# A change to a kernel

A Trainium2 kernel in raw Bass. Each change is traced through the code before it is run; then its result is given, and at the end why.

## The inputs

From the reference program:

~~~python
D_MODEL = 1024
BATCH = 1
SEQ = 256
DEPTH = 1
HEAD_DIM = 64
N_HEADS = 4
BRANCH_W = N_HEADS * HEAD_DIM
N_BRANCH = 4
Q_BLOCK = 128
CMP_BLOCK = 32
SEL_BLOCK = 64
SEL_TOPK = 16
NSA_WINDOW = 512
SWA_WINDOW = 128
SWA_KV_HEADS = 2
RET_CHUNK = 128
RMS_EPS = 1e-6
LN_EPS = 1e-5
NEG_INF = -1e30
TINY = 1e-30
FORCED_SCORE = 1e4
IN_WIDTHS = (
    BRANCH_W, 6 * HEAD_DIM, 3 * N_HEADS, BRANCH_W,
    BRANCH_W, SWA_KV_HEADS * HEAD_DIM, SWA_KV_HEADS * HEAD_DIM, BRANCH_W,
    BRANCH_W, BRANCH_W, BRANCH_W, BRANCH_W,
    BRANCH_W, BRANCH_W, BRANCH_W, BRANCH_W,
)
IN_W = sum(IN_WIDTHS)
IN_OFFSETS = tuple(int(v) for v in np.cumsum(IN_WIDTHS)[:-1])
DEPTH_2 = 2
N_A_LAYERS = DEPTH_2 // 2
N_B_LAYERS = DEPTH_2 - N_A_LAYERS
CONV_WIDTH = 31
DIFF_HEADS = 8
DIFF_HEAD_DIM = 64
DIFF_V_DIM = 2 * DIFF_HEAD_DIM
ROT_DIM = DIFF_HEAD_DIM // 4
ROPE_THETA = 500000.0
MEM_TOKENS = 256
MEM_HEADS = 4
MEM_HEAD_DIM = D_MODEL // MEM_HEADS
SUBLN_EPS = 1e-5
def setup_inputs(seed=0):
    out = dict(first_inputs(seed))
    for name, value in second_inputs(seed + 1).items():
        if name != "x":
            out[name + "_2"] = value
    return out
def setup_inputs(seed=0):
    import zlib
    import numpy as np
    out = dict(_drawn_inputs(seed))
    spreads = {}
    factors = {'b_ada': 3.063,
     'norm_g': 3.098,
     'cmp_pos': 8.0,
     'sink': 8.0,
     'norm_mix_2': 3.468,
     'norm_mem_2': 8.0,
     'norm_ffn_2': 3.117,
     'norm_final_2': 2.963,
     'conv_b_pw1_2': 5.93,
     'conv_ln_g_2': 2.907,
     'conv_ln_b_2': 5.5,
     'conv_b_pw2_2': 3.209,
     'kv_norm_2': 4.857,
     'diff_lambda_k1_2': 4.685,
     'diff_lambda_k2_2': 5.248,
     'diff_subln_g_2': 6.195}
    for name, (base, spread) in spreads.items():
        noise = np.random.default_rng([zlib.crc32(name.encode()), seed]).standard_normal(out[name].shape)
        drawn = base * np.exp(spread * noise) if base else spread * noise
        out[name] = jnp.asarray(drawn.astype(out[name].dtype))
    for name, factor in factors.items():
        out[name] = (out[name] * factor).astype(out[name].dtype)
    return out
~~~

## The kernel

This version passes the check below. Parts that the changes do not touch are left out, as marked.

~~~python
from contextlib import ExitStack
import numpy as np
import concourse.bass as bass
from concourse import mybir
F32 = mybir.dt.float32
F32R = mybir.dt.float32r
I32 = mybir.dt.int32
ALU = mybir.AluOpType
ACT = mybir.ActivationFunctionType
AX = mybir.AxisListType
P = 128
D = 1024
S = 256
NT = S // P
KT = D // P
HD = 64
NH = 4
BW = NH * HD
CMP = 32
NC = S // CMP
TAPS = 31
# ... lines 22 to 27 left out
CK, CN = 4, 512
# ... lines 29 to 56 left out
    first = np.zeros((P, FIRST_W), np.float32)
# ... lines 58 to 71 left out
    rows = np.arange(NH * NC)[:, None] // NC
    first[:NH * NC, 3712:3968] = rows == (np.arange(BW)[None, :] // HD)
    return common, first
ORDER = (3, 2, 1, 0)
def chunks(w, tiles, cols):
    view = w.rearrange("(k p) n -> p k n", p=P)
    return [([(view[:, f:min(f + CK, tiles), c:c + n], n) for c, n in cols], min(CK, tiles - f), None) for f in range(0, tiles, CK)]
def modulation(ada, name, n):
    at = ("shift", "scale", "gate").index(name) * D + n * CN
    return [(pieces, nk, (name, n, f)) for f, (pieces, nk, _) in zip(range(0, KT, CK), chunks(ada, KT, [(at, CN)]))]
def weight_plan(w):
    plan = []
    def add(m, *blocks, tiles=KT):
        for cols in blocks:
            plan.extend(chunks(m, tiles, cols))
    def square(m):
        for f in range(0, KT, CK):
            for c in range(0, D, CN):
                plan.append(chunks(m, KT, [(c, CN)])[f // CK])
    def even(m, tiles=KT):
# ... lines 92 to 98 stand in the diff
        plan.extend(part + [gate.pop(0)])
    add(w_in, [(W_A_KV + 3 * HD, HD), (W_A_KV + 5 * HD, HD + 3 * NH + BW)], [(W_A_Q, BW + 3 * HD), (W_A_KV + 4 * HD, HD)])
    for i in ORDER:
        gates, branches = ([[(m, tiles, c)] for c in range(0, D, CN)] for m, tiles in ((w["w_merge"][0, i], KT), (w["w_br"][0, i], BW // P)))
        for group in ([gates[0] + gates[1], branches[0] + branches[1]] if i == ORDER[-1] else [gates[0] + branches[0], gates[1] + branches[1]]):
            for m, tiles, c in group:
                add(m, [(c, CN)], tiles=tiles)
    add(w["mem_w_k_2"][0], [(0, CN)])
    square(w["w_out"][0])
    add(w["mem_w_k_2"][0], [(CN, CN)])
    pw1 = w["conv_w_pw1_2"][0]
    add(pw1, *[[(c, S), (D + c, S)] for c in range(0, D, S)])
    def memory(layer):
        even(w["mem_w_k_2"][layer])
        even(w["mem_w_v_2"][layer])
    def memory_use(layer):
        even(w["mem_w_q_2"][layer])
        square(w["mem_w_o_2"][layer])
    def feed(layer):
        g, u, d = w["ffn_w_gate_2"][layer], w["ffn_w_up_2"][layer], w["ffn_w_down_2"][layer]
        for f in range(2):
            plan.extend(chunks(m, KT, [(0, CN)])[f] for m in (g, u))
# ... lines 121 to 125 left out
        for f in range(0, KT, CK):
            plan.append(([(gv[:, f:f + CK, c:FF], FF - c), (uv[:, f:f + CK, c:FF], FF - c)], CK, None))
# ... lines 128 to 139 left out
    return plan
# ... lines 141 to 150 left out
        self.k, self.name, self.eng = k, name, eng
        self.n, self.met, self.last, self.chunk, self.logs = 0, {}, None, 0, False
    def tells(self, sem, *events):
        self.n += 1
        self.last = At(self.name, self.n, sem, self.k.counted(sem, 1))
        self.mark(*events)
        return self.k.sem(sem), 1
# ... lines 158 to 162 left out
    def wait_ge(self, *events):
        if self.k.dry:
            return
        for e in events:
            at = self.k.told[e] if isinstance(e, (str, tuple)) else e
            if at is not None and self.met.get(at.line, 0) < at.n:
                self.eng.wait_ge(self.k.sem(at.sem), at.value)
                self.met[at.line] = at.n
# ... lines 171 to 173 left out
    def take(self, key):
        if key not in self.at:
            self.at[key] = len(self.keys)
            self.keys.append(key)
        return self.of(key)
    def of(self, key):
        return self.tensors[self.at.get(key, 0) % len(self.tensors)]
    def free(self, key):
        return ("free", self.name, key)
    def before(self, key):
        i = self.at.get(key, 0) - len(self.tensors)
        return self.free(self.keys[i]) if i >= 0 else None
class Operand:
    def __init__(self, name, parts, before=None):
        self.name, (self.high, self.low, *parts), self.before = name, parts, before
# ... lines 189 to 193 left out
    def free(self, chunk):
        return ("taken", self.before, chunk) if self.before else None
class Kernel:
    N_RAW, N_SPLIT = 4, 3
    def __init__(self, nc, ctx, w, out):
        self.nc, self.ctx, self.w, self.out = nc, ctx, w, out
        self.told, self.sems, self.dry = {}, {}, True
        self.plan = weight_plan(w)
        self.split = [i for i, (_, _, into) in enumerate(self.plan) if into is None]
        self.whole_weights = {into: i for i, (_, _, into) in enumerate(self.plan) if into}
# ... lines 204 to 217 left out
    def pair(self, name, tiles, n=S, at=None):
        step = 4 * tiles * n
        return tuple(self.sb(f"{name}_{part}", [P, tiles, n], F32R, None if at is None else at + i * step)[:, :, :]
                     for i, part in enumerate(("high", "low")))
# ... lines 222 to 252 left out
        self.pe, self.vec, self.act, self.pool, self.sp = (
            Lane(self, name, eng) for name, eng in zip(("pe", "vec", "act", "pool", "sp"), engines))
    def layout(self):
# ... lines 256 to 268 left out
        self.H_first, self.H_merged, self.H_conv, self.H_ln, self.H_kv, self.H_q, self.H_att = (
            ops[name] for name in ("first", "merged", "conv", "ln", "kv", "q", "att"))
        self.H_mem, self.H_ffn = ([ops[f"{name}{layer}"] for layer in range(2)] for name in ("mem", "ffn"))
        self.w_raw = [self.sb(f"w_raw{i}", [P, CK * CN]) for i in range(self.N_RAW)]
# ... lines 273 to 279 left out
        self.two_roots, self.neg_lam, self.c_silu = self.stat("two roots", 2 * NT), self.stat("neg lambda", 1), self.stat("c silu", KT)
# ... lines 281 to 284 left out
        self.product = Ring("product", [bank(f"product{i}") for i in range(4)])
        self.small = Ring("small", [bank(f"small{i}") for i in range(4)])
# ... lines 287 to 299 left out
    def layout_condition(self):
# ... lines 301 to 304 left out
        self.sums_of = {"scale": self.gains[0], "shift": self.gains[1], "gate": self.gate}
# ... lines 306 to 389 left out
def alternate(*gens):
    gens = list(gens)
    while gens:
        for gen in list(gens):
            said = next(gen, "end")
            while said == "piece":
                yield said
                said = next(gen, "end")
            if said == "end":
                gens.remove(gen)
            else:
                yield said
def chain(*gens):
    for g in gens:
        yield from g
def chunk_view(k, t, i):
    pieces, nk, _ = k.plan[i]
    n = sum(n for _, n in pieces)
    return t[:, 0:nk * n].rearrange("p (k n) -> p k n", k=nk)
def act_split(k, n):
    if n < len(k.split):
        i, j = k.split[n], n % k.N_SPLIT
        k.act.wait_ge(("weights", i), ("multiplied", n - k.N_SPLIT) if n >= k.N_SPLIT else None)
        k.act.eng.activation(chunk_view(k, k.w_high[j], i), chunk_view(k, k.w_raw[i % k.N_RAW], i), ACT.Copy).then_inc(
            *k.act.tells("weights_high", ("weights high", i)))
def vec_split(k, n):
    if n < len(k.split):
        i, j = k.split[n], n % k.N_SPLIT
        raw, high, low = (chunk_view(k, t, i) for t in (k.w_raw[i % k.N_RAW], k.w_high[j], k.w_low[j]))
        k.vec.wait_ge(("weights high", i), ("weights", i), ("multiplied", n - k.N_SPLIT) if n >= k.N_SPLIT else None)
# ... lines 420 to 430 stand in the diff
            V.eng.tensor_scalar(total, raw[:, j, :], number, None, ALU.mult).then_inc(*V.tells("modulations"))
        else:
            V.eng.scalar_tensor_tensor(total, raw[:, j, :], number, total, ALU.mult, ALU.add).then_inc(
                *V.tells("modulations", (name, n), ("weights low", i)))
def act_chunk(k):
    i = k.act.chunk
    k.act.chunk += 1
    act_split(k, i + k.N_SPLIT - 1)
def vec_chunk(k):
    i = k.vec.chunk
    k.vec.chunk += 1
    vec_split(k, i + k.N_SPLIT - 1)
def pe_block(k, key, x, tiles, items, order=None, inside={}, early={}):
    pe = k.pe
    for b in range(1 + max(i[0] for i in items)):
        k.product.take((key, b))
    if order is None:
        order = [(first, items) for first in range(0, tiles, CK)]
    else:
        order = [(first, [i for i in items if i[0] in mine]) for first, mine in order]
    started = set()
    for step, (first, part) in enumerate(order):
        i = pe.chunk
        pe.chunk += 1
        high, low = (chunk_view(k, t[i % k.N_SPLIT], k.split[i]) for t in (k.w_high, k.w_low))
        pe.wait_ge(("weights low", k.split[i]), x.ready(first // CK))
        n = 0
        for b, off, t, col, w in part:
            bank = k.product.of((key, b))
            if b not in started:
                pe.wait_ge(k.product.before((key, b)))
            for j, kt in enumerate(range(first, min(first + CK, tiles))):
                for xs, ws in ((x.low, high), (x.high, low), (x.high, high)):
                    if t is None:
                        a, r, wide = ws[:, j, col:col + P], xs[:, kt, :], S
                    else:
                        a, r, wide = xs[:, kt, t * P:(t + 1) * P], ws[:, j, col:col + w], w
                    mm = pe.eng.matmul(bank[:, off:off + wide], a, r, start=b not in started, stop=True, skip_group_check=True)
                    started.add(b)
                    n += 1
                    if (step, n) in early:
                        mm.then_inc(*pe.tells("products", early[step, n]))
                    if (step, n) in inside:
                        inside[step, n]()
        mm.then_inc(*pe.tells("products", ("products", key, step), ("products", key), ("multiplied", i), x.taken(first // CK)))
        yield step
def tokens(w=CN):
    return [(t, 0, t, 0, w) for t in range(NT)]
FEATURES = [(i // 2, S * (i % 2), None, P * i, P) for i in range(CK)]
def pe_apart(k, key, ring, x):
# ... lines 481 to 483 left out
    for step, first in enumerate(range(0, KT, CK)):
        i = pe.chunk
        pe.chunk += 1
        high, low = (chunk_view(k, t[i % k.N_SPLIT], k.split[i]) for t in (k.w_high, k.w_low))
        pe.wait_ge(("weights low", k.split[i]), x.ready(step))
        for b in range(CK):
# ... lines 490 to 492 left out
            for j in range(CK):
                pe.eng.matmul(bank[:, :].rearrange("p (i n) -> p i n", n=S), high[:, j, column], x.parts[:, :, first + j, :], start=first + j == 0,
                              stop=True, skip_group_check=True)
                mm = pe.eng.matmul(bank[:, 0:S], low[:, j, column], x.high[:, first + j, :], start=False, stop=True, skip_group_check=True)
            if step:
                mm.then_inc(*pe.tells("products", ("products", key, b), ("multiplied", i), x.taken(step)))
        if not step:
            mm.then_inc(*pe.tells("products", ("multiplied", i), x.taken(step)))
        yield step
def pe_columns(k, key, x, tiles, inside={}, early={}):
    return pe_block(k, key, x, tiles, tokens(), None, inside, early)
def pe_square(k, key, x, inside={}):
    return pe_block(k, key, x, KT, [(2 * n + t, 0, t, 0, CN) for n in range(2) for t in range(NT)],
                    [(first, (2 * n, 2 * n + 1)) for first in range(0, KT, CK) for n in range(2)], inside)
def pe_turn(k, key, src, cols, *ready):
    bank = k.small.take(key)
# ... lines 509 to 512 left out
def turned_views(k, key, x, tile0, t, n=CK):
    at = slice(tile0, tile0 + n)
    hi, lo = (v[:, at, t * P:(t + 1) * P] for v in (x.high, x.low))
    return hi, lo, k.small.of(key)[:, 0:P * n].rearrange("p (k n) -> p k n", n=P)
def act_turn(k, key, x, tile0, t, n=CK, scale=1.0):
    hi, _, ps = turned_views(k, key, x, tile0, t, n)
    k.act.wait_ge(x.free(tile0 // CK), ("turned", key))
    k.act.eng.activation(hi, ps, ACT.Copy, scale=scale).then_inc(*k.act.tells("operand_high", ("operand high", key)))
def vec_turn(k, key, x, tile0, t, n=CK, scale=None):
    hi, lo, ps = turned_views(k, key, x, tile0, t, n)
    k.vec.wait_ge(x.free(tile0 // CK), ("turned", key), ("operand high", key))
    if scale is None:
        low = k.vec.eng.tensor_tensor(lo, ps, hi.bitcast(F32), ALU.subtract)
    else:
        low = k.vec.eng.scalar_tensor_tensor(lo, ps, scale, hi.bitcast(F32), ALU.mult, ALU.subtract)
    low.then_inc(*k.vec.tells("operand_low", x.ready(tile0 // CK), k.small.free(key)))
def pool_row(k, sem, dst, vector, *events):
    k.pool.eng.dma_start(dst, vector.rearrange("(a n) -> a n", a=1).broadcast_to((P, vector.shape[0]))).then_inc(*k.landed(sem, *events))
def pool_inverse_root(k, key, sums, width, eps, ready, scale=1.0):
# ... lines 532 to 540 left out
class Norm:
    def __init__(self, k, name, x=None, of=None):
        self.k, self.name, self.x, self.of = k, name, x, of or name
# ... lines 544 to 566 left out
        k, key = self.k, (self.name, n, b)
        bank = k.small.take(key)
# ... lines 569 to 576 left out
    def turned(self, n, b):
        for j in range(2):
            f = CK * n + 2 * b + j
            yield self.x.high[:, f, :], self.x.low[:, f, :], self.k.small.of((self.name, n, b))[:, j * S:(j + 1) * S], self.k.vcol[self.name][:, f:f + 1]
# ... lines 581 to 591 left out
        V = self.k.vec
# ... lines 593 to 599 left out
def pe_add_to_x(k, key, x, norm, inside={}):
    for _ in pe_square(k, key, x, {**inside, **norm.pe_behind(3, 0, WIDE_PLACES)}):
# ... lines 602 to 620 left out
def vec_add(k, bank, done, norm, n, t, scale=None, *ready):
    V, x, ps = k.vec, k.X[:, t, n * CN:(n + 1) * CN], k.product.of(bank)[:, :]
    V.wait_ge(done, *ready)
    if scale is None:
        add = V.eng.tensor_tensor(x, x, ps, ALU.add)
    else:
        add = V.eng.scalar_tensor_tensor(x, ps, scale, x, ALU.mult, ALU.add)
    add.then_inc(*V.tells("x_sums", ("x", norm.name, n, t), k.product.free(bank)))
ROWS = {"norm_g": 0, "shift": KT, "scale": 2 * KT}
def pool_condition(k):
    w, g = k.w, k.pool
    for name, vector in (("norm_g", w["norm_g"][0]), ("shift", w["b_ada"][0, 0:D]), ("scale", w["b_ada"][0, D:2 * D])):
        g.eng.dma_start(k.cond_rows[ROWS[name]:ROWS[name] + KT, :], vector.rearrange("(k p) -> k p", p=P)).then_inc(*k.landed("load_rows", "condition rows"))
    g.eng.memset(k.gate[:, :], 0.0).then_inc(*g.tells("pool_steps"))
    g.wait_ge(g.last)
    g.eng.dma_start(k.gate[0:1, :], w["b_ada"][0:1, 2 * D:3 * D]).then_inc(*k.landed("load_gate_bias", "gate bias"))
    pool_inverse_root(k, "first", k.stat(("sums", "first"), NT), D, RMS_EPS, "first squares")
    at = 0
    for source, row, n in VECTORS.values():
        vector = w[source] if row is None else w[source][row]
        g.eng.dma_start(k.vector_rows[at:at + n, :], vector.rearrange("(k p) -> k p", p=P)).then_inc(*k.landed("load_vectors", "vectors"))
        at += n
    g.ended("condition")
    g.wait_ge(*k.all_ended("condition"))
def pe_columns_of(k, name, n):
    key, at = ("columns", n), CK * ("scale", "shift").index(name)
    bank = k.product.take(key)
    k.pe.wait_ge((name, n), "common", None if at else k.product.before(key))
    for j in range(CK):
# ... lines 650 to 655 stand in the diff
        k.pe.wait_ge("scaled x", k.small.before(("x", n, b)))
        for j in range(2):
            for t in range(NT):
                c = (CK * n + 2 * b + j) * P
                tr = k.pe.eng.transpose(bank[:, j * S + t * P:j * S + (t + 1) * P], k.scaled_x[:, t, c:c + P], k.ident)
        tr.then_inc(*k.pe.tells("turned", ("x turned", n, b)))
def pe_condition(k):
    pe, tr = k.pe, k.pe.eng.transpose
    pe.wait_ge("common", "c row")
    tr(k.small.take("c")[:, 0:KT], k.c_row[:, :], k.ident[0:KT, 0:KT]).then_inc(*pe.tells("turned", "c turned"))
    pe.wait_ge("condition rows")
    tr(k.small.take("condition")[:, 0:3 * KT], k.cond_rows[:, :], k.ident[0:3 * KT, 0:3 * KT]).then_inc(*pe.tells("turned", "condition turned"))
    pe_columns_of(k, "scale", 0)
# ... lines 669 to 675 stand in the diff
    for b in range(2):
        for j in range(2):
            f = 2 * b + j
            A.wait_ge(("x turned", n, b), ("columns copied", n), ("whole free", n))
            A.eng.activation(k.whole[:, f, :], k.small.of(("x", n, b))[:, S * j:S * (j + 1)], ACT.Identity, scale=columns[:, f:f + 1],
                             bias=columns[:, CK + f:CK + f + 1]).then_inc(*A.tells("whole", k.small.free(("x", n, b))))
        at = slice(CK * n + 2 * b, CK * n + 2 * b + 2)
        A.wait_ge(A.last)
        A.eng.activation(k.H_first.high[:, at, :], k.whole[:, 2 * b:2 * b + 2, :], ACT.Copy).then_inc(*A.tells("operand_high", ("first high", n, b)))
def act_condition(k):
    A = k.act
    A.wait_ge("c turned")
    A.eng.activation(k.c_silu, k.small.of("c")[:, 0:KT], ACT.Silu).then_inc(*A.tells("c_silu", "c silu", k.small.free("c")))
    sums = k.stat(("sums", "first"), NT)
    for t in range(NT):
        A.wait_ge("x loaded")
        A.eng.activation(k.scaled_x[:, t, :], k.X[:, t, :], ACT.Square, accum_out=sums[:, t:t + 1]).then_inc(*A.tells("squares", "first squares"))
    for t in range(NT):
        A.wait_ge(A.last, ("root", "first"))
# ... lines 695 to 701 left out
def vec_first_columns(k, n):
    V, columns, ps = k.vec, k.stat(("columns", n), 2 * CK), k.product.of(("columns", n))
    at = slice(CK * n, CK * (n + 1))
    gain, bias, scale = (k.cond_cols[:, ROWS[name]:ROWS[name] + KT][:, at] for name in ("norm_g", "shift", "scale"))
    V.wait_ge(V.last, ("columns", n))
    V.eng.tensor_tensor(columns[:, 0:CK], ps[:, 0:CK], scale, ALU.add).then_inc(*V.tells("vec_steps"))
    V.eng.tensor_tensor(columns[:, CK:2 * CK], ps[:, CK:2 * CK], bias, ALU.add).then_inc(*V.tells("vec_steps", k.product.free(("columns", n))))
    V.wait_ge(V.last)
    V.eng.scalar_tensor_tensor(columns[:, 0:CK], columns[:, 0:CK], 1.0, gain, ALU.add, ALU.mult).then_inc(*V.tells("columns_copied", ("columns copied", n)))
def vec_first_low(k, n):
    V = k.vec
    for b in range(2):
        at = slice(CK * n + 2 * b, CK * n + 2 * b + 2)
        V.wait_ge(("first high", n, b))
        V.eng.tensor_tensor(k.H_first.low[:, at, :], k.whole[:, 2 * b:2 * b + 2, :], k.H_first.high[:, at, :].bitcast(F32), ALU.subtract).then_inc(
            *V.tells("operand_low", k.H_first.ready(n), ("whole free", n + 1)))
def vec_condition(k):
    V = k.vec
    V.mark(("whole free", 0))
    for name in ("scale", "shift"):
        for first in range(0, KT, CK):
# ... lines 723 to 735 stand in the diff
    V.ended("condition")
    V.wait_ge(*k.all_ended("condition"))
def table(k, name, *dims):
    at, n = FIRST[name]
    v = k.tables[:, at:at + n]
    return v.rearrange("p (a b) -> p a b", a=dims[0]) if dims else v
def pool_tables(k, names):
    at, end = FIRST[names[0]][0], sum(FIRST[names[-1]])
    k.pool.eng.dma_start(k.tables[:, at:end], k.w["first_constants"][:, at:end]).then_inc(*k.landed("load_" + names[0], *names))
def act_heads(k, key, b, dst, event, *ready):
    A, bank = k.act, k.product.of((key, b))[:, :].rearrange("p (j n) -> p j n", n=S)
    A.wait_ge(("products", key, 1), *ready)
    heads = dst.rearrange("p (j i) n -> p i j n", i=2)
    for i in range(2):
        A.eng.activation(heads[:, i], bank[i * HD:(i + 1) * HD], ACT.Copy).then_inc(
            *A.tells("heads", event, *([k.product.free((key, b))] if i else [])))
def act_qk(k, key, q, kk, event, *ready):
    for step in range(2):
        act_chunk(k)
# ... lines 755 to 771 left out
    V, w_z, branch = k.vec, zt.shape[-1], key[0]
# ... lines 773 to 786 left out
    bank = k.small.take(key)
# ... lines 788 to 791 left out
def pe_mix_keys(k, key, slot, v, h, done, values, *events):
    bank, vh, mm = k.small.take(key), slice(h * HD, (h + 1) * HD), k.pe.eng.matmul
    k.pe.wait_ge(done, values, k.small.before(key))
    mm(bank[:, 0:HD], slot[:, 0:P], v[:, 0, vh], start=True, stop=True, skip_group_check=True)
    mm(bank[:, HD:2 * HD], slot[:, P:S], v[:, 0, vh], start=False, stop=True, skip_group_check=True)
    mm(bank[:, HD:2 * HD], slot[:, S:S + P], v[:, 1, vh], start=False, stop=True, skip_group_check=True).then_inc(
# ... lines 798 to 804 left out
    V = k.vec
# ... lines 806 to 808 left out
    key, y = ("y", branch), k.y_ring.of(branch)
    bank = k.small.take(key)
# ... lines 811 to 814 left out
def turned_y_views(k, branch):
    x = k.y_op[branch]
    hi, lo = (v.rearrange("p k (t n) -> p t k n", t=NT) for v in (x.high, x.low))
# ... lines 818 to 827 left out
def pe_merge_gate(k, i, n):
    return pe_columns(k, ("gate", i, n), k.H_first, KT)
def act_merge_gate(k, i, n):
    A, key = k.act, ("gate", i, n)
# ... lines 832 to 848 left out
    V, key, gate = k.vec, ("branch", i, n), ("gate", i, n)
# ... lines 850 to 852 left out
        at, g, bank = k.merged[:, t, n * CN:(n + 1) * CN], slot[:, t, :], k.product.of((key, t))[:, :]
# ... lines 854 to 898 left out
def pe_retention(k, h):
    pe_score_keys(k, ("d", h), k.q_d, k.k_d, h, "d_qk")
# ... lines 901 to 906 left out
    V, key, decay = k.vec, ("d", h), table(k, "decay", NH)
    bank, slot = k.small.of(key), k.rows.of(key)
# ... lines 909 to 913 left out
def vec_retention_norm(k):
    V, y, g = k.vec, k.y_ring.of("d"), NT * NH
# ... lines 916 to 918 left out
    def wide(s):
        return s.unsqueeze(2).broadcast_to((P, g, HD))
# ... lines 921 to 934 left out
    pe, key, n, (rows, turned) = k.pe, ("c", h), S + P, k.stick_rings
# ... lines 936 to 938 left out
    sp, sums, after = turned.of(key), k.small.take(("c sums", h)), table(k, "after")
# ... lines 940 to 948 left out
    A, key, n, (rows, turned) = k.act, ("c", h), S + P, k.stick_rings
    bank, zt, sp = k.small.of(key)[:, 0:n], rows.of(key)[:, 0:n], turned.of(key)[:, 0:n]
    A.wait_ge(A.last, ("scores", key), rows.before(key))
    A.eng.activation(zt, bank, ACT.Copy, scale=HD ** -0.5).then_inc(*A.tells("sticks_act"))
    A.wait_ge(turned.before(key))
    A.eng.activation(sp, bank, ACT.Abs, scale=HD ** -0.5).then_inc(*A.tells("sticks_act", k.small.free(key)))
# ... lines 955 to 958 left out
    A.eng.activation(sp, sp, ACT.Exp, scale=-1.0).then_inc(*A.tells("sticks_act"))
    A.wait_ge(A.last)
    A.eng.activation(sp, sp, ACT.Ln, bias=1.0).then_inc(*A.tells("sticks_act", ("softplus", h)))
# ... lines 962 to 969 left out
    V, strict, key, n, (rows, turned) = k.vec, table(k, "strict"), ("c", h), S + P, k.stick_rings
# ... lines 971 to 979 left out
    bank = k.small.of(("c sums", h))
# ... lines 981 to 988 left out
def pe_softmax(k, name, q, kk_of, v_of, heads, t, queries, values):
    key, nk, pe = (name, heads[0], t), P * (t + 1), k.pe
    scores = k.small.take((key, "scores"))
    pe.wait_ge(queries, k.small.before((key, "scores")))
    for i, h in enumerate(heads):
        mm = pe.eng.matmul(scores[:, i * nk:(i + 1) * nk], q[:, h, t * P:(t + 1) * P], kk_of(h)[:, 0:nk],
                           start=i == 0, stop=True, skip_group_check=True)
    mm.then_inc(*pe.tells("scores", ("scores", key)))
# ... lines 997 to 1001 left out
    for i, h in enumerate(heads):
        for j in range(t + 1):
            b = i * (t + 1) + j
            mm = pe.eng.matmul(mixed[:, i * HD:(i + 1) * HD], p[:, b * P:(b + 1) * P], v_of(h, j),
                               start=b == 0, stop=True, skip_group_check=True)
    mm.then_inc(*pe.tells("mixed", ("mixed", key), k.turned.free(key)))
def pe_turn_rows(k, key, nh, nk, done):
    bank, rows = k.small.take((key, "turned")), k.rows.of(key)
# ... lines 1010 to 1019 left out
    A, key, nh, nk = k.act, (name, heads[0], t), len(heads), P * (t + 1)
# ... lines 1021 to 1032 left out
def vec_softmax(k, name, heads, t, bias, y, room=None, gate=None, sink=False, add=False):
    V, key, nh, nk, h0 = k.vec, (name, heads[0], t), len(heads), P * (t + 1), heads[0]
# ... lines 1035 to 1061 left out
    wide = inv.unsqueeze(2).broadcast_to((P, nh, HD))
# ... lines 1063 to 1072 left out
def pe_compressed(k):
    pe = k.pe
    bank = k.small.take("pos")
# ... lines 1076 to 1081 left out
    bank = k.small.take("cmp")
    pe.wait_ge("cmp blocks", "cmp_w1", k.small.before("cmp"))
    for t in range(CMP // 2):
        mm = pe.eng.matmul(bank[:, 0:2 * NC], k.cmp_w1[:, t, :], k.cmp_t[:, :, :, t].rearrange("p j c -> p (j c)"), start=t == 0, stop=t == CMP // 2 - 1)
    mm.then_inc(*pe.tells("compressed", "cmp"))
# ... lines 1087 to 1092 left out
    bank = k.small.take("cmp scores")
    pe.wait_ge("cmp keys copied", k.small.before("cmp scores"))
    for t in range(NT):
        for h in range(NH):
            c = (t * NH + h) * NC
            mm = pe.eng.matmul(bank[:, c:c + NC], k.q_a[:, h, t * P:(t + 1) * P], kc[0:HD, :], start=c == 0, stop=True, skip_group_check=True)
    mm.then_inc(*pe.tells("scores", "cmp scores"))
    yield
    bank, s, half = k.small.take("cmp turned"), k.rows.of("cmp"), NH * NC
# ... lines 1102 to 1106 left out
    bank, p = k.small.take("cmp mixed"), k.turned.of("cmp")
    pe.wait_ge("cmp turned copied", "cmp values copied", k.small.before("cmp mixed"))
    for t in range(NT):
        mm = pe.eng.matmul(bank[:, t * BW:(t + 1) * BW], p[0:half, t * P:(t + 1) * P], k.k_c[0:half, 0, :], start=t == 0, stop=True, skip_group_check=True)
    mm.then_inc(*pe.tells("mixed", "cmp mixed", k.turned.free("cmp")))
# ... lines 1112 to 1129 left out
def vec_compressed(k, y):
    V, half = k.vec, NH * NC
# ... lines 1132 to 1135 left out
    for j in range(2):
        rows, at = k.cmp_t[:, j, :, :], slice(j * CMP // 2, (j + 1) * CMP // 2)
        V.wait_ge(V.last, "cmp rows")
        V.eng.tensor_tensor(rows, rows, pos[:, at].unsqueeze(1).broadcast_to((P, NC, CMP // 2)), ALU.add).then_inc(*V.tells("cmp_blocks", "cmp blocks"))
# ... lines 1140 to 1146 left out
    V.eng.tensor_copy(hid4[HD:P, :].rearrange("p (h c) -> p h c", h=NH), hid[HD:P, :].unsqueeze(1).broadcast_to((HD, NH, NC))).then_inc(
# ... lines 1148 to 1153 left out
    V.eng.scalar_tensor_tensor(vc.rearrange("p (h d) -> p h d", d=HD), k.small.of("cmp values")[0:half, 0:HD].unsqueeze(1).broadcast_to((half, NH, HD)),
# ... lines 1155 to 1161 left out
    def wide(x):
        return x.unsqueeze(2).broadcast_to((P, g, NC))
# ... lines 1164 to 1237 left out
    def group(name, heads, t):
        key = (name, heads[0], t)
        k.rows.take(key)
        yield
        k.turned.take(key)
        yield
    def cmp():
        for _ in range(3):
            yield
        k.rows.take("cmp")
        yield
        k.turned.take("cmp")
        yield
    def norm():
        k.rows.take("d squares")
        yield
    b, sel, win = ([group(name, hs, t) for hs, t in GROUPS] for name in ("b", "sel", "win"))
    finish = {name: (norm() if name == "d" else (), lambda: None, lambda: None) for name in "dcba"}
    interleave(lane, branch_queues(lane, told, [d(h) for h in range(NH)], [c(h) for h in range(NH)], b, a_order(sel, cmp(), win), finish, nothing()), fill())
# ... lines 1257 to 1263 stand in the diff
        yield from pe_block(k, "b_qk", k.H_first, KT, FEATURES[:3])
        yield from pe_block(k, "b_vz", k.H_first, KT, tokens(384))
        yield from pe_block(k, "a_vz", k.H_first, KT, tokens(2 * HD + 3 * NH + BW))
        yield from pe_block(k, "a_qk", k.H_first, KT, FEATURES)
        yield from merge_steps(lambda i, n: pe_merge_gate(k, i, n), lambda i, n: pe_merge_branch(k, i, n))
    def mem():
        for n in range(D // CN):
            bank = k.small.take(("gate sums", n))
            k.pe.wait_ge(("gate", n), k.small.before(("gate sums", n)))
            k.pe.eng.matmul(bank[:, :], k.ones, k.gate[:, n * CN:(n + 1) * CN], start=True, stop=True).then_inc(*k.pe.tells("spread", ("gate sums", n)))
        yield
        for t in range(NT):
            for g in range(0, KT, CK):
                pe_turn(k, ("mem row", g, t), k.mem_rows[:, t, :], [P * (g + i) for i in range(CK)], "mem rows")
            yield
    b = [pe_softmax(k, "b", k.q_b, lambda h: k.k_b[:, h // 2, :], lambda h, j: k.v_b[:, j, (h // 2) * HD:(h // 2 + 1) * HD], hs, t, "b_q", "b_v")
         for hs, t in GROUPS]
    sel = [pe_softmax(k, "sel", k.q_a, lambda h: k.k_sel[:, :], lambda h, j: k.v_sel[:, j, :], hs, t, "a_q", "a_v") for hs, t in GROUPS]
# ... lines 1282 to 1285 left out
def act_branches(k):
# ... lines 1287 to 1301 left out
        bank = k.product.of(("a_qk", 1))
# ... lines 1303 to 1310 left out
    def fill():
        yield from alternate(act_qk(k, "d_qk", k.q_d, k.k_d, "d_qk"), act_vz(k, "d_vz", k.v_d, k.z["d"]))
# ... lines 1313 to 1319 left out
    def mem():
        A.wait_ge(("y gated", "a"))
        yield
        for t in range(NT):
            for g in range(0, KT, CK):
                act_turn(k, ("mem row", g, t), k.mem_op, g, t)
# ... lines 1326 to 1331 left out
def vec_branches(k):
    V, told = k.vec, dict.fromkeys("abcd", 0)
    y_b, y_a = k.y_ring.of("b"), k.y_ring.of("a")
    def fill():
        yield from alternate(vec_chunks(k, 2), vec_vz(k, "d_vz", BW, k.z["d"]))
# ... lines 1337 to 1343 left out
    def mem():
# ... lines 1345 to 1349 left out
        for t in range(NT):
            for g in range(0, KT, CK):
                vec_turn(k, ("mem row", g, t), k.mem_op, g, t)
# ... lines 1353 to 1359 left out
    interleave(V, branch_queues(V, told, [vec_retention(k, h) for h in range(NH)], [vec_stick(k, h) for h in range(NH)], b,
                                a_order(sel, vec_compressed(k, y_a), win), finish, mem()), fill())
def vec_a_vz(k):
    V = k.vec
# ... lines 1364 to 1420 left out
    V = k.vec
# ... lines 1422 to 1438 left out
        bank, x, hn = ("w_out", 2 * n + t), k.X[:, t, at], k.HN[:, t, at]
# ... lines 1440 to 1467 left out
def pe_memory_keys(k, layer, inside=({}, {})):
    for n in range(D // CN):
        yield from pe_block(k, ("keys", layer, n), k.mem_op, KT, FEATURES, inside=inside[n])
# ... lines 1471 to 1473 left out
    A, key = k.act, ("keys", layer, n)
# ... lines 1475 to 1479 left out
    A, key = k.act, ("values", layer, n)
# ... lines 1481 to 1484 left out
def act_memory_keys(k, layer, inside={}):
    for out in (act_keys_out, act_values_out):
        for n in range(D // CN):
            for step in range(2):
                act_chunk(k)
                if out is act_keys_out and (n, step) in inside:
                    inside[n, step]()
# ... lines 1492 to 1494 left out
def pe_memory(k, layer):
    pe, norm = k.pe, k.norms["mem", layer]
    drain(pe_block(k, ("mem q", layer, 0), k.H_mem[layer], KT, FEATURES, inside=norm.pe_behind(0, 1, NARROW_PLACES)))
    second = pe_block(k, ("mem q", layer, 1), k.H_mem[layer], KT, FEATURES)
# ... lines 1499 to 1512 left out
def pe_memory_scores(k, layer, h):
    key, pe = ("mem", layer, h), k.pe
    bank = k.small.take((key, "scores"))
    pe.wait_ge(("mem q", layer, h), ("mem keys", layer), k.small.before((key, "scores")))
    for t in range(NT):
        for j in range(MHT):
            kt = h * MHT + j
            mm = pe.eng.matmul(bank[:, t * S:(t + 1) * S], k.q_mem[:, kt, t * P:(t + 1) * P], k.mem_keys[:, kt, :],
                               start=t == 0 and j == 0, stop=True, skip_group_check=True)
    mm.then_inc(*pe.tells("scores", ("scores", key)))
def pe_memory_turn(k, layer, h):
    key, pe = ("mem", layer, h), k.pe
    bank, s = k.small.take((key, "turned")), k.rows.of(key)[:, :].rearrange("p (t n) -> p t n", t=NT)
# ... lines 1526 to 1529 left out
def pe_memory_mix(k, layer, h):
    key, pe = ("mem", layer, h), k.pe
    bank, p = k.small.take((key, "mixed")), k.turned.of(key)
    pe.wait_ge(("turned rows", key), ("mem values", layer), k.small.before((key, "mixed")))
    for f in range(MHT):
        c = (h * MHT + f) * P
        for j in range(2):
            mm = pe.eng.matmul(bank[:, f * S:(f + 1) * S], k.mem_values[:, j, c:c + P], p[:, j * S:(j + 1) * S],
                               start=f == 0 and j == 0, stop=True, skip_group_check=True)
    mm.then_inc(*pe.tells("mixed", ("mixed", key), k.turned.free(key)))
def act_memory_q(k, layer, h):
    A, key, (n, b) = k.act, ("mem q", layer, h // 2), (h // 2, h % 2)
# ... lines 1542 to 1545 left out
    A, key, scales = k.act, ("mem", layer, h), k.stat(("scales", layer), NT)
# ... lines 1547 to 1585 left out
def attended_views(k, layer, h):
    o, at = k.o_mem[layer], slice(h * MHT, (h + 1) * MHT)
    return o.high[:, at, :], o.low[:, at, :], k.small.of((("mem", layer, h), "mixed"))[:, :].rearrange("p (k n) -> p k n", n=S)
# ... lines 1589 to 1598 left out
    V, key = k.vec, ("mem", layer, h)
# ... lines 1600 to 1606 left out
def vec_memory_shares(k, layer, h):
    V, key = k.vec, ("mem", layer, h)
# ... lines 1609 to 1612 left out
    V.eng.tensor_tensor(s, s, inv.unsqueeze(2).broadcast_to((P, NT, S)), ALU.mult).then_inc(*V.tells("shares", ("shares", key)))
def vec_memory(k, layer):
    V = k.vec
    norm, scale = k.norms["mem", layer], (D // MH) ** -0.5
# ... lines 1617 to 1649 left out
def pe_feed(k, layer):
    pe, norm, H, hidden = k.pe, k.norms["ffn", layer], k.H_ffn[layer], k.hidden[layer]
    wide2 = FEATURES + [(b + 2, *item) for b, *item in FEATURES]
    for step in pe_block(k, ("both", layer), H, KT, wide2, [(first, banks) for first in range(0, KT, CK) for banks in ((0, 1), (2, 3))],
# ... lines 1654 to 1663 left out
    drain(pe_block(k, ("ffn last", layer), H, KT, FEATURES))
    after = k.norms["after", layer]
# ... lines 1666 to 1715 left out
    after = k.norms["after", layer]
# ... lines 1717 to 1729 left out
def vec_feed(k, layer, beside=None):
    V, norm, beside = k.vec, k.norms["ffn", layer], iter(beside or ())
    two_roots = k.ffn_roots[:, :].unsqueeze(1).broadcast_to((P, 2, S))
    def gates(n, done, banks):
        slot = k.mids.take((layer, n))
        for b, bank in enumerate(banks):
# ... lines 1736 to 1738 left out
    def ups(n, done, banks):
        slot = k.mids.of((layer, n))
        for b, bank in enumerate(banks):
            f, hidden = CK * n + 2 * b, k.hidden[layer]
            at, ps = mid_view(slot, b), k.product.of(bank)[:, :].rearrange("p (k n) -> p k n", n=S)
            hi, lo = hidden.high[:, f:f + 2, :], hidden.low[:, f:f + 2, :]
# ... lines 1745 to 1749 left out
        bank = ring.of((key, f))
# ... lines 1751 to 1764 left out
    def ups_of_last(n):
# ... lines 1766 to 1775 left out
        for b in range(2):
            f, at = CK * n + 2 * b, mid_view(slot, b)
            V.wait_ge(("hidden", layer, f), ("hidden high", layer, f))
            V.eng.tensor_tensor(hidden.low[:, f:f + 2, :], at, hidden.high[:, f:f + 2, :].bitcast(F32), ALU.subtract).then_inc(
# ... lines 1780 to 1782 left out
        key = ("both", layer)
# ... lines 1784 to 1809 left out
    key = ("ffn last", layer)
    gates(FULL, ("products", key), [(key, 0)])
    ups(FULL, ("products", key), [(key, 1)])
    after = k.norms["after", layer]
# ... lines 1814 to 1830 left out
    after = k.norms["after", layer]
# ... lines 1832 to 1844 left out
SHARED_TILE, VEC_TAPS = VEC_TILES[-1], TAPS - 4
# ... lines 1846 to 1863 left out
def pe_conv(k):
# ... lines 1865 to 1867 left out
    def tap_products():
        yield
        for n, (f, group) in enumerate(TAP_GROUPS):
# ... lines 1871 to 1875 left out
            for i, tap in enumerate(group):
                mm = pe.eng.matmul(bank[:, 0:S], slot[:, i, :], k.conv_in[:, f, tap:tap + S], start=tap in (0, VEC_TAPS) and i == 0, stop=tap == TAPS - 1)
            mm.then_inc(*pe.tells("taps", ("taps", f), k.diagonals.free(n)))
# ... lines 1879 to 1881 left out
    for n in range(KT // 2):
        drain(pe_block(k, ("glu", n), k.H_conv, KT, GLU))
# ... lines 1884 to 1897 left out
    bank = k.small.take("ln means")
    pe.wait_ge("mean_of", k.small.before("ln means"))
    for f in order:
        pe.wait_ge(("conv out", f))
        mm = pe.eng.matmul(bank[:, 0:S], k.mean_of[:, :], k.conv_out[:, f, :], start=f == order[0], stop=f == order[-1])
    mm.then_inc(*pe.tells("ln_sums", "ln means"))
    next(fill, None)
    bank = k.small.take("ln squares")
    pe.wait_ge(k.small.before("ln squares"))
    for f in range(KT):
        pe.wait_ge(("ln squared", f // CK))
        mm = pe.eng.matmul(bank[:, 0:S], k.mean_of[:, :], k.HN[:, :, :].rearrange("p t (k n) -> p (t k) n", n=S)[:, f, :], start=f == 0, stop=f == KT - 1)
    mm.then_inc(*pe.tells("ln_sums", "ln squares"))
    bank = k.small.take("ln variances")
    pe.wait_ge("ln variance", k.small.before("ln variances"))
    for t in range(NT):
        mm = pe.eng.matmul(bank[:, t:t + 1], k.variance[:, t * P:(t + 1) * P], k.ident[:, 0:1], start=t == 0, stop=True, skip_group_check=True)
    mm.then_inc(*pe.tells("ln_sums", "ln variances turned"))
    next(fill, None)
    bank = k.small.take("ln roots")
# ... lines 1918 to 1926 left out
def act_conv(k):
# ... lines 1928 to 1957 left out
        slot, key = k.glu.take(n), ("glu", n)
# ... lines 1959 to 1979 left out
    for h in range(2):
        A.wait_ge(("ln scaled", h))
        for f in range(h * CK, (h + 1) * CK):
            y = k.conv_out[:, f, :]
            A.eng.activation(y, y, ACT.Silu, scale=k.vcol["ln_g"][:, f:f + 1], bias=k.vcol["ln_b"][:, f:f + 1]).then_inc(*A.tells("ln_silu", ("ln silu", h)))
# ... lines 1985 to 1988 left out
def vec_conv(k):
    V, pad = k.vec, TAPS - 1
# ... lines 1991 to 2027 left out
        key = ("glu", n)
# ... lines 2029 to 2047 left out
    means = k.small.of("ln means")[:, 0:S].unsqueeze(1).broadcast_to((P, CK, S))
# ... lines 2049 to 2064 left out
    roots, o = k.small.of("ln roots")[:, 0:S].unsqueeze(1).broadcast_to((P, CK, S)), k.H_ln
# ... lines 2066 to 2069 left out
    for h in range(2):
        at = slice(h * CK, (h + 1) * CK)
        V.wait_ge(("ln silu", h), o.free(h))
        V.eng.tensor_copy(o.high[:, at, :], y[:, at, :]).then_inc(*V.tells("vec_steps"))
        V.wait_ge(V.last)
        V.eng.tensor_tensor(o.low[:, at, :], y[:, at, :], o.high[:, at, :].bitcast(F32), ALU.subtract).then_inc(*V.tells("operand_low", o.ready(h)))
# ... lines 2076 to 2098 left out
    V, n = k.vec, ROT // 2
# ... lines 2100 to 2145 left out
    A, key = k.act, (name, n, t)
# ... lines 2147 to 2154 left out
def vec_rotate(k, name, n, t):
    V, r, nh = k.vec, ROT // 2, DH
    heads = k.attended[:, t, n * CN:(n + 1) * CN].rearrange("p (h d) -> p h d", d=HD)
    r1, r2 = heads[:, :, 0:r], heads[:, :, r:2 * r]
    c, s = (v[:, t * r:(t + 1) * r].unsqueeze(1).broadcast_to((P, nh, r)) for v, _, _ in rope_views(k))
    key = (name, n, t)
# ... lines 2161 to 2177 left out
def pe_differential(k):
# ... lines 2179 to 2209 left out
    def group(heads, t):
        nh, nk, key = len(heads), P * (t + 1), ("diff", heads[0], t)
        for c in range(2):
# ... lines 2213 to 2215 left out
            for i, h in enumerate(heads):
                mm = pe.eng.matmul(bank[:, i * nk:(i + 1) * nk], k.q_t[r, h, t * P:(t + 1) * P], k.k_t[r, h, 0:nk],
                                   start=i == 0, stop=True, skip_group_check=True)
            mm.then_inc(*pe.tells("scores", ("scores", key, c)))
# ... lines 2220 to 2229 left out
        for i, h in enumerate(heads):
            for j in range(t + 1):
                b = i * (t + 1) + j
                mm = pe.eng.matmul(bank[:, i * P:(i + 1) * P], p[:, b * P:(b + 1) * P], k.vals[:, j, h * P:(h + 1) * P],
                                   start=b == 0, stop=True, skip_group_check=True)
        mm.then_inc(*pe.tells("mixed", ("mixed", key), k.turned.free(key)))
# ... lines 2236 to 2346 left out
def vec_differential(k):
# ... lines 2348 to 2387 left out
    def group(heads, t):
        nh, nk, key = len(heads), P * (t + 1), ("diff", heads[0], t)
        rows = []
        for c in range(2):
            bank, s = k.small.of((key, c)), k.rows.take((key, c))[:, :].rearrange("p (h n) -> p h n", n=nk)
            mask = k.causal[:, 2 * P - nk:2 * P].unsqueeze(1).broadcast_to((P, nh, nk))
# ... lines 2394 to 2415 left out
    def finish_half(half):
# ... lines 2417 to 2428 left out
        for t in range(NT):
            o, root = k.attended[:, t, at].rearrange("p (h d) -> p h d", d=P), k.stat(("root", ("sub", half, t)), hs)
            V.wait_ge(("root", ("sub", half, t)))
            V.eng.tensor_tensor(o, o, root.unsqueeze(2).broadcast_to((P, hs, P)), ALU.mult).then_inc(*V.tells("sub_scaled", ("sub scaled", half, t)))
# ... lines 2433 to 2443 left out
def vec_vectors(k):
    k.vec.wait_ge(k.vec.last, "vectors turned")
    k.vec.eng.tensor_copy(k.vector_cols[:, :], k.small.of("vectors")[:, 0:N_VECTOR_ROWS]).then_inc(
        *k.vec.tells("vector_columns", "vector columns", k.small.free("vectors")))
def act_vectors(k):
    k.act.wait_ge("vector columns")
# ... lines 2450 to 2474 left out
def sp_program(k):
    sp, w = k.sp, k.w
    sp.eng.dma_start(k.common[:, :], w["common_constants"]).then_inc(*k.landed("load_common", "common"))
    sp.eng.dma_start(k.c_row[:, :], w["c"][0].rearrange("(k p) -> k p", p=P)).then_inc(*k.landed("load_c", "c row"))
    for i, (pieces, _, into) in enumerate(k.plan):
        at, j = 0, i % k.N_RAW
        if into == ("shift", 0, 0):
            sp.eng.dma_start(k.X[:, :, :], w["x"][0].rearrange("(t p) n -> p t n", p=P)).then_inc(*k.landed("load_x", "x loaded"))
        for src, n in pieces:
            sp.wait_ge(("weights low", i - k.N_RAW) if i >= k.N_RAW else None)
            sp.eng.dma_start(chunk_view(k, k.w_raw[j], i)[:, :, at:at + n], src).then_inc(*k.landed(f"load_w{j}", ("weights", i)))
# ... lines 2486 to 2507 left out
def build(nc, w, out):
    with ExitStack() as ctx:
        k = Kernel(nc, ctx, w, out)
        for dry in (True, False):
            k.begin(dry)
            with nc.allow_non_contiguous_dma(reason="256 numbers, a row of partitions each"):
# ... lines 2514 to 2534 left out
~~~

## The check

Each version is built for the chip and then run in the instruction-level simulator with its race detector on. The run must end, and the outputs must be finite and agree with the reference within bounds. A version can fail by a data race, a semaphore race, a deadlock, NaN or inf, wrong values, a read of memory that it has not written, or a refusal by the build. The simulator fills memory that was never written with NaN and refuses most reads of bytes that still belong to an earlier tile.

## Change 1, to the kernel above

~~~diff
--- before.py
+++ after.py
@@ -92,7 +92,8 @@
         add(m, *[[(c, CN)] for c in range(0, D, CN)], tiles=tiles)
     ada, w_in = w["w_ada"][0], w["w_in"][0]
     first_in, shift = chunks(w_in, KT, [(W_D_Q, 512)]), modulation(ada, "shift", 1)
-    plan.extend(modulation(ada, "scale", 0) + modulation(ada, "shift", 0) + modulation(ada, "scale", 1) + first_in[:1] + shift)
+    scale = modulation(ada, "scale", 1)
+    plan.extend(modulation(ada, "scale", 0) + modulation(ada, "shift", 0) + scale[:1] + first_in[:1] + scale[1:] + shift)
     gate = modulation(ada, "gate", 0) + modulation(ada, "gate", 1)
     d_vz, c_qk, c_vz, b_qk, b_vz = (chunks(w_in, KT, [block]) for block in ((W_D_V, 512), (W_C_Q, 512), (W_C_V, 512), (W_B_Q, 384), (W_B_V, 384)))
     for part in (d_vz[:1] + first_in[1:], d_vz[1:] + c_qk, c_vz + b_qk[:1], b_qk[1:] + b_vz):
@@ -420,11 +421,11 @@
         k.vec.eng.tensor_tensor(low, raw, high.bitcast(F32), ALU.subtract).then_inc(*k.vec.tells("weights_low", ("weights low", i)))
         if i + 1 < len(k.plan) and k.plan[i + 1][2] and k.plan[i + 1][2][0] == "gate":
             vec_modulation(k, *k.plan[i + 1][2])
-def vec_modulation(k, name, n, first):
+def vec_modulation(k, name, n, first, rows=range(CK)):
     V, i = k.vec, k.whole_weights[name, n, first]
     raw, total = chunk_view(k, k.w_raw[i % k.N_RAW], i), k.sums_of[name][:, n * CN:(n + 1) * CN]
     V.wait_ge("c silu", ("weights", i), "gate bias" if name == "gate" else None)
-    for j in range(CK):
+    for j in rows:
         number = k.c_silu[:, first + j:first + j + 1]
         V.wait_ge(V.last)
         if first + j == 0 and name != "gate":
@@ -650,6 +651,18 @@
         c = (CK * n + j) * P
         mm = k.pe.eng.matmul(bank[:, at + j:at + j + 1], k.sums_of[name][:, c:c + P], k.ones[:, 0:1], start=at + j == 0, stop=True, skip_group_check=True)
     mm.then_inc(*k.pe.tells("columns", key))
+def pe_sum_rows(k, name, n, first):
+    i, key = k.whole_weights[name, n, first], ("row", name, n)
+    raw, bank = chunk_view(k, k.w_raw[i % k.N_RAW], i), k.product.take(key)
+    k.pe.wait_ge("c silu", ("weights", i), k.product.before(key))
+    for j in range(CK):
+        mm = k.pe.eng.matmul(bank[:, :], k.c_silu[:, first + j:first + j + 1].broadcast_to((P, P)), raw[:, j, :], start=j == 0, stop=j == CK - 1)
+    mm.then_inc(*k.pe.tells("row_sums", key, ("weights low", i)))
+def vec_add_row(k, name, n):
+    V, key = k.vec, ("row", name, n)
+    total = k.sums_of[name][0:1, n * CN:(n + 1) * CN]
+    V.wait_ge(V.last, key)
+    V.eng.tensor_tensor(total, total, k.product.of(key)[0:1, :], ALU.add).then_inc(*V.tells("modulations", (name, n), k.product.free(key)))
 def pe_turn_x(k, n):
     for b in range(2):
         bank = k.small.take(("x", n, b))
@@ -669,7 +682,7 @@
     pe_columns_of(k, "shift", 0)
     for n in range(2):
         pe_turn_x(k, n)
-    pe_columns_of(k, "scale", 1)
+    pe_sum_rows(k, "scale", 1, CK)
     pe.ended("condition")
 def act_first_half(k, n):
     A, columns = k.act, k.stat(("columns", n), 2 * CK)
@@ -723,13 +736,14 @@
             vec_modulation(k, name, 0, first)
     V.wait_ge("condition turned")
     V.eng.tensor_copy(k.cond_cols[:, :], k.small.of("condition")[:, 0:3 * KT]).then_inc(*V.tells("cond_cols", k.small.free("condition")))
-    vec_modulation(k, "scale", 1, 0)
+    vec_modulation(k, "scale", 1, 0, range(0, 2))
     vec_first_columns(k, 0)
-    vec_modulation(k, "scale", 1, CK)
+    vec_modulation(k, "scale", 1, 0, range(2, CK))
     vec_split(k, 0)
     vec_first_low(k, 0)
-    for first in range(0, KT, CK):
-        vec_modulation(k, "shift", 1, first)
+    vec_modulation(k, "shift", 1, 0)
+    vec_add_row(k, "scale", 1)
+    vec_modulation(k, "shift", 1, CK)
     vec_first_columns(k, 1)
     vec_split(k, 1)
     vec_first_low(k, 1)
@@ -1257,7 +1271,7 @@
 def pe_branches(k):
     told = dict.fromkeys("abcd", 0)
     def fill():
-        yield from alternate(pe_block(k, "d_qk", k.H_first, KT, FEATURES, inside={(0, 28): lambda: pe_columns_of(k, "shift", 1)}),
+        yield from alternate(pe_block(k, "d_qk", k.H_first, KT, FEATURES, inside={(0, 20): lambda: pe_columns_of(k, "scale", 1), (0, 28): lambda: pe_columns_of(k, "shift", 1)}),
                              pe_columns(k, "d_vz", k.H_first, KT))
         yield from pe_block(k, "c_qk", k.H_first, KT, FEATURES)
         yield from pe_columns(k, "c_vz", k.H_first, KT)
~~~

### Trace

1. The hunks in order.
   - `weight_plan`: scale-1 is split around `first_in[:1]`. The order becomes scale0 = 0,1; shift0 = 2,3; scale1 first = 4; first_in[0] = 5; scale1 second = 6; shift1 = 7,8. The raw slots follow `i % 4`.
   - `vec_modulation`: gains `rows`, which limits the j loop.
   - `pe_sum_rows`, `vec_add_row`: new. They take one product-ring bank under key `("row", name, n)`, use semaphore `row_sums`, and add into row 0 of `sums_of["scale"]`.
   - `pe_condition`: `pe_columns_of(k, "scale", 1)` is replaced by `pe_sum_rows(k, "scale", 1, CK)`.
   - `vec_condition`: reordered, with chunk 4 in two halves and `vec_add_row` in place of the vector pass over chunk 6.
   - `pe_branches`: `pe_columns_of(k, "scale", 1)` now runs inside `d_qk` step 0 after matmul 20.

2. Plan and raw slots. Is each chunk still released? Chunk 4 (slot 0) gets `("weights low", 4)` from `vec_modulation`, last at j=3 of its second call. Chunk 5 (slot 1) is `split[0]`, released by `vec_split(k, 0)`. Chunk 6 (slot 2) gets `("weights low", 6)` from `mm.then_inc(*k.pe.tells("row_sums", key, ("weights low", i)))`. Chunks 7 and 8 (slots 3, 0) are released by the vector engine. The loader waits `("weights low", i - k.N_RAW)`, so chunk 10 waits on the PE event. The lookup goes by `at.line` and `at.sem`, so a PE event serves equally. The list of split chunks keeps its order: first_in[0], then d_vz[0], first_in[1], d_vz[1]. This closes.

3. `vec_modulation` with rows. For scale 1, first 0, j=0 writes `total` with `tensor_scalar`; j=1 accumulates. `vec_first_columns(k, 0)` follows, then j=2,3. Each trip has `V.wait_ge(V.last)`, so the read-after-write on `total` is covered across the interruption. `("scale", 1)` is marked by j=1,2,3 and lastly by `vec_add_row`. The old code also marked this name many times and needed the last one, so the consumer is after the row add. This closes.

4. `pe_sum_rows` arithmetic and operands. Stationary: `c_silu[:, 4+j:5+j].broadcast_to((P, P))`, fp32, 128×128 with step 0 along the free dimension. Moving: `raw[:, j, :]`, fp32, 512 columns. Output: 512 fp32 values, one 2 KiB bank. Every output row holds the sum over j and partitions of c·w for rows 512 to 1023. `vec_add_row` adds only row 0 into `total[0:1]`. `pe_columns_of` then contracts `total` over partitions with `k.ones[:, 0:1]`, so the sum counts once. The values are right. The vector add has one PSUM input and one SBUF input, which the Trainium skill's PSUM page allows (at most one tensor input from PSUM). `c_silu` is written under "c silu", which is waited; the raw slot under `("weights", 6)`, also waited.

5. Product-ring positions. The ring has four banks: `Ring("product", [bank(f"product{i}") for i in range(4)])`, and `take` gives the next index to each new key. In the old order: `("columns",0)` = 0, `("columns",1)` = 1, `("d_qk",0)` = 2, `("d_qk",1)` = 3, `("d_vz",0)` = 4, `("d_vz",1)` = 5. So d_vz waited only for the two column keys, in banks 0 and 1.
   In the new order: `("columns",0)` = 0 (the shift-0 call takes the same key, no new index). `("row","scale",1)` = 1. Then `pe_block` for d_qk takes 2 and 3 on its first `next`. After matmul 20 of its step 0, `pe_columns_of(k, "scale", 1)` takes `("columns",1)` = 4, bank 0. Step 0 has 4 items × 4 tiles × 3 = 48 matmuls, so n=20 is reached. Then d_vz starts: `("d_vz",0)` = 5, bank 1, and `("d_vz",1)` = 6, bank 2.

6. What do these positions wait for? `before` returns `self.free(self.keys[i])` with i = index − 4. `("columns",1)` waits free of `("columns",0)`, told by `vec_first_columns(k, 0)`, which needs nothing later on the PE. `("d_vz",0)` waits free of the row key, told by `vec_add_row`. `("d_vz",1)` waits free of `("d_qk",0)`, since 6 − 4 = 2. Is bank 2 released before d_vz step 0 needs it?

7. The order on the PE. `alternate` runs d_qk step 0, then d_vz step 0, then d_qk step 1, then d_vz step 1; the yielded steps are integers, not "piece", so each yield passes to the other generator. The plan order d_qk, d_vz, d_qk, d_vz agrees. In d_vz step 0, `tokens()` has b=0 and b=1, and for b=1 not yet started the code runs `pe.wait_ge(k.product.before((key, b)))`. That wait stands on the PE queue ahead of d_qk step 1.

8. Who tells the free of `("d_qk", 0)`? `act_heads` frees `(key, b)` after `A.wait_ge(("products", key, 1), *ready)`, and `act_qk` for "d_qk" is the consumer of this block; part of its body is left out. Yet both d_qk banks accumulate over steps 0 and 1, so any useful release needs `("products", "d_qk", 1)`, told at the end of step 1. Step 1 stands behind the PE wait. So PE waits for ScalarE, and ScalarE for a PE instruction further down the same in-order stream. The `met` shortcut does not remove the wait, since no earlier PE wait can have met an event of the act lane that is told only after step 1.

9. Could another product take, between the listed ones, shift the indices? `mem` and the branch queues visible here take from `small`. Pool and condition steps take nothing from product. The late `pe_columns_of(k, "shift", 1)` at n=28 reuses key `("columns",1)`. The index 6 for `("d_vz",1)` stands.

10. Remaining place: `("columns",1)` inside d_qk waits `("scale", 1)`, told by `vec_add_row`, which follows shift chunk 7 and `vec_first_low(k, 0)`. Chunk 7 needs only slot 3, released by shift 0, so this wait is met. No access in the earlier part is unordered.

11. Weighing. The condition part runs through with right values. Then the PE queue stops at the second bank of d_vz step 0, on every schedule, because the extra ring key shifts d_vz onto a d_qk bank still being accumulated. The forecast is a deadlock. The only competing risk is a refusal of the step-0 stationary operand, on which the Trainium skill does not say.

Verdict before the run: it deadlocks (chance of passing: 4 in 100).

### Result

The version deadlocked.

~~~text
DeadlockException: Deadlock detected!
simulate(): machine quiescent with 51 timeline(s) still parked — deadlock:
  core 0 I-183: parked on SemWait { wait: SyncWait { sync_type: semaphore, id: 108, ant_name: Some("weights_low"), wait_mode: sem_ge_imm, wait_value: Some(5), wait_reg: None }, receive_overhead_ns: 0 }
  core 0 I-2080: parked on SemWait { wait: SyncWait { sync_type: semaphore, id: 130, ant_name: Some("products"), wait_mode: sem_ge_imm, wait_value: Some(2), wait_reg: None }, receive_overhead_ns: 8 }
  core 0 I-2417: parked on SemWait { wait: SyncWait { sync_type: semaphore, id: 121, ant_name: Some("weights_high"), wait_mode: sem_ge_imm, wait_value: Some(5), wait_reg: None }, receive_overhead_ns: 11 }
  core 0 I-2884: parked on SemWait { wait: SyncWait { sync_type: semaphore, id: 134, ant_name: Some("values"), wait_mode: sem_ge_imm, wait_value: Some(3), wait_reg: None }, receive_overhead_ns: 8 }
[cut]
~~~

## Trying a fix

Steps 5 to 8 hold. The message, which is cut, parks I-2080 on `products` value 2, told at the end of d_vz step 0; the waits for 5 on `weights_high` and `weights_low` follow behind it. The row sums must take no ring index of their own.

~~~diff
--- before.py
+++ after.py
@@ -654,6 +654,6 @@
 def pe_sum_rows(k, name, n, first):
     i, key = k.whole_weights[name, n, first], ("row", name, n)
-    raw, bank = chunk_view(k, k.w_raw[i % k.N_RAW], i), k.product.take(key)
-    k.pe.wait_ge("c silu", ("weights", i), k.product.before(key))
+    raw, bank = chunk_view(k, k.w_raw[i % k.N_RAW], i), k.product.take(("columns", n))
+    k.pe.wait_ge("c silu", ("weights", i), k.product.before(("columns", n)))
     for j in range(CK):
         mm = k.pe.eng.matmul(bank[:, :], k.c_silu[:, first + j:first + j + 1].broadcast_to((P, P)), raw[:, j, :], start=j == 0, stop=j == CK - 1)
@@ -663,5 +663,5 @@
     total = k.sums_of[name][0:1, n * CN:(n + 1) * CN]
     V.wait_ge(V.last, key)
-    V.eng.tensor_tensor(total, total, k.product.of(key)[0:1, :], ALU.add).then_inc(*V.tells("modulations", (name, n), k.product.free(key)))
+    V.eng.tensor_tensor(total, total, k.product.of(("columns", n))[0:1, :], ALU.add).then_inc(*V.tells("modulations", (name, n)))
 def pe_turn_x(k, n):
     for b in range(2):
~~~

The row sums and the second column group share bank 1, so d_qk keeps indices 2 and 3 and d_vz 4 and 5. The bank is reused safely: `pe_columns_of(k, "scale", 1)` waits for `("scale", 1)`, last told by the row add, and its first matmul starts a fresh group. `("d_vz", 1)` waits for the columns' release, asked for at matmul 28 of d_qk step 0. The left-out layout could still hide a later fault, but a pass is likely. Chance of passing: 87 in 100.

The patched version passed the check.

The run confirms that the shared bank removes the deadlock and that the values hold; the patched version was not run on a chip. The patch cures the fault and keeps every part of the change. It adds no order, since the scale columns already waited for `("scale", 1)`. The statement above that the row sums must take no ring index of their own is too strong: what the patch needs is that `("columns", 1)` is again taken ahead of the d_qk keys. Another place, untested, is to keep the row key and take `("columns", 1)` in `pe_condition`, which puts d_vz behind the row and the columns.

## Why change 1 failed

Rule, from the code: `Ring.before` makes a key wait for the release of the key as many places earlier as the ring has banks, four in `product`. Before the change both column keys were taken in `pe_condition`, ahead of d_qk, so the two d_vz keys waited for them and not for d_qk. By the Trainium skill's page on debugging hangs, unsatisfiable semaphore waits hang a chip too (not run).

The trace in hindsight. Steps 5 to 8 decided it: the places, then the PE wait ahead of d_qk step 1. In step 9 the words on condition steps hold only beyond the takes that step 5 lists, since `pe_columns_of` and `pe_sum_rows` run in `pe_condition` and take from `product`. Step 8 rested partly on the left-out body of `act_qk`, though the printed `act_heads` already waits for step 1. Step 11 blames the extra ring key, which is not the deciding part. Without that key, but with `("columns", 1)` still taken inside d_qk, the places would be 1 and 2 for d_qk, 3 for the columns and 4 and 5 for d_vz, so `("d_vz", 1)` would still wait for `("d_qk", 0)`. The late take of `("columns", 1)` is what puts d_vz behind a d_qk bank. The result settles the other doubt in step 11: the build accepted the broadcast stationary operand, and the patched version, which keeps it, passed.

To carry over. When a change takes a new key from a rotating bank ring, or moves or removes a take, renumber the following keys and check that none waits for a bank whose release needs a later instruction on the same queue.
